# A change to a kernel

A Trainium2 kernel in raw Bass. Each change is traced through the code before it is run; then its result is given, and at the end why.

## The inputs

From the reference program:

~~~python
D_MODEL = 1024
BATCH = 1
SEQ = 256
DEPTH = 1
N_HEADS = 8
HEAD_DIM = 64
ATTN_WIDTH = N_HEADS * HEAD_DIM
KV_RANK = 128
IDX_HEADS = 8
IDX_DIM = 64
TOPK_MAX = 256
Q_BLOCK = 128
CHUNK = 128
GMLP_GROUPS = 4
GMLP_GROUP_DIM = 128
GMLP_WIDTH = GMLP_GROUPS * GMLP_GROUP_DIM
NUM_BUCKETS = 32
MAX_DISTANCE = 128
N_GROUPS = 4
EXPERTS_PER_GROUP = 8
N_EXPERTS = N_GROUPS * EXPERTS_PER_GROUP
TOP_K_INNER = 2
D_FF_EXPERT = 256
EPS = 1e-6
IN_SIZES = (ATTN_WIDTH, KV_RANK, IDX_HEADS * IDX_DIM, IDX_DIM, IDX_HEADS, GMLP_WIDTH, GMLP_WIDTH, D_MODEL, D_MODEL)
IN_COLS = ATTN_WIDTH + KV_RANK + IDX_HEADS * IDX_DIM + IDX_DIM + IDX_HEADS + 2 * GMLP_WIDTH + 2 * D_MODEL
DEPTH_2 = 2
D_RG = D_MODEL
RG_HEADS = 8
RG_HEAD_DIM = D_RG // RG_HEADS
D_ML = D_MODEL
ML_HEADS = 4
ML_HEAD_DIM = D_ML // ML_HEADS
D_MIX = D_RG + D_ML
D_IN = 2 * D_RG + 3 * D_ML
CONV_WIDTH = 4
RG_C = 8.0
ML_CHUNK = 128
_drawn_inputs = setup_inputs
def setup_inputs(seed=0):
    out = dict(first_inputs(seed))
    for name, value in second_inputs(seed + 1).items():
        if name != "x":
            out[name + "_2"] = value
    return out
def setup_inputs(seed=0):
    import zlib
    import numpy as np
    out = dict(_drawn_inputs(seed))
    spreads = {}
    factors = {'kv_norm_g': 4.859,
     'ln_v_g': 8.0,
     'ln_v_b': 8.0,
     'b_spatial': 8.0,
     'norm2_g': 3.461,
     'router_group_b': 3.947,
     'router_expert_b': 3.647,
     'final_norm_g': 5.505,
     'norm_g_2': 8.0,
     'rg_conv_b_2': 6.334,
     'rg_w_a_2': 3.06,
     'rg_b_a_2': 8.0,
     'rg_b_x_2': 8.0,
     'ml_conv_b_2': 8.0,
     'ml_w_if_2': 8.0,
     'ml_norm_g_2': 8.0,
     'final_g_2': 2.854}
    for name, (base, spread) in spreads.items():
        noise = np.random.default_rng([zlib.crc32(name.encode()), seed]).standard_normal(out[name].shape)
        drawn = base * np.exp(spread * noise) if base else spread * noise
        out[name] = __import__('jax').numpy.asarray(drawn.astype(out[name].dtype))
    for name, factor in factors.items():
        out[name] = (out[name] * factor).astype(out[name].dtype)
    return out
~~~

## The kernel

This version passes the check below. Parts that the changes do not touch are left out, as marked.

~~~python
from contextlib import ExitStack
import numpy as np
import concourse.bass as bass
from concourse import mybir
F32 = mybir.dt.float32
ALU = mybir.AluOpType
ACT = mybir.ActivationFunctionType
AX = mybir.AxisListType
P = 128
T = 256
TT = T // P
D = 1024
KB = D // P
HEADS, HD = 8, 64
RANK = 128
TOPK = min(256, T // 4)
BUCKETS = 32
GROUPS, GDIM = 4, 128
EG, EPG = 4, 8
EXPERTS = EG * EPG
FF = 256
EPS = 1e-6
LAYERS = 2
MLH, MLD = 4, 256
TAPS = 4
PAD = TAPS - 1
XW = T + 4
VW = MLD + 1
CW = 256
RING = 6
SLOTS = 64
PAIRS = EXPERTS // 2
BIG = 1e30
MASKED, TAKEN = -1e38, -3e38
SCALE = HD ** -0.5
IDX_SCALE = (8 ** -0.5) * (64 ** -0.5)
C_Q, C_CKV, C_QI, C_KI, C_WI, C_U, C_V, C_GA, C_GB = 0, 512, 640, 1152, 1216, 1224, 1736, 2248, 3272
V_NORM, V_ADA, V_RCW, V_MCW, V_RCB, V_BA, V_BX, V_LAM = 0, 8, 32, 64, 96, 104, 112, 120
OUT_ORDER = ((0, 0), (0, 1), (1, 0), (1, 1), (0, 2), (1, 2), (0, 3), (1, 3))
MIX_BANKS = (7, 4, 0, 1)
ADA_CHUNKS = LAYERS * 3 * D // CW
ADA_LAG = 2
ADA_POOL = 17
LOG1P = [1.0 / k for k in (17, 15, 13, 11, 9, 7, 5, 3)]
class Banks:
    def __init__(self, banks, done, free):
        self.banks, self.done, self.free = banks, done, free
        self.put, self.got, self.names = 0, 0, {}
    def acquire(self, pe, name=None):
        n = self.put
        self.put += 1
        self.names[name] = n + 1
        if n >= len(self.banks):
            pe.wait_ge(self.free, n + 1 - len(self.banks))
        return self.banks[n % len(self.banks)]
    def take(self, eng):
        n = self.got
        self.got += 1
        eng.wait_ge(self.done, n + 1)
        return self.banks[n % len(self.banks)]
    def upto(self, name):
        return self.names[name]
    def bank(self, n):
        return self.banks[(n - 1) % len(self.banks)]
class Chain:
    def __init__(self, eng, sem):
        self.eng, self.sem, self.count = eng, sem, {}
    def skip(self, sem, n):
        self.count[sem.name] = self.count.get(sem.name, 0) + n
    def __call__(self, ins, sem=None):
        sem = sem or self.sem
        n = self.count.get(sem.name, 0) + 1
        self.count[sem.name] = n
        ins.then_inc(sem, 1)
        self.eng.wait_ge(sem, n)
def build(nc, a, out):
    with ExitStack() as ctx:
        def sb(name, shape):
            return ctx.enter_context(nc.sbuf_tensor(name, shape, F32))
        def sem(name):
            return ctx.enter_context(nc.semaphore(name))
        psum = [ctx.enter_context(nc.psum_tensor(f"bank{i}", [P, 512], F32)) for i in range(8)]
# ... lines 83 to 88 left out
        s0, s1, s2, s3, s4 = (sb(f"s{i}", [P, MLH * 2 * VW]) for i in range(5))
        z0, z1, s5, s6, s7 = (sb(n, [P, 2048]) for n in ("z0", "z1", "s5", "s6", "s7"))
        vaug_t = sb("vaug", [P, TT * MLH * VW])
        w4 = sb("w4", [P, 1024])
# ... lines 93 to 101 left out
        colA = sb("colA", [P, 32])
        rowsL = sb("rowsL", [P, LAYERS, P])
        rowsM = sb("rowsM", [16, LAYERS, P])
        colL = sb("colL", [P, LAYERS, P])
        colM = sb("colM", [P, LAYERS, 16])
        small = sb("small", [P, 64])
        rt_b = sb("rt_b", [1, EG + EXPERTS])
        wif = sb("wif", [P, LAYERS, 24, 8])
        bif = sb("bif", [MLH, LAYERS, 2])
        csil = sb("csil", [P, KB])
        adac = sb("adac", [P, LAYERS, 3 * KB])
        allone = sb("allone", [P, P])
        gs = sb("gs", [P, KB])
        n4 = sb("n4", [P, 2, KB])
        lam = sb("lam", [P, 5, LAYERS, KB])
        hb = sb("hb", [P, LAYERS, 2 * KB])
        rsc = sb("rsc", [MLH, 4])
        cols = sb("cols", [P, 4, MLH])
        logit = sb("logit", [P, TT, EG + EXPERTS])
        comb = sb("comb", [P, TT, EXPERTS])
        rt = sb("rt", [P, 128])
        desc = sb("desc", [P, EPG])
        m8 = sb("m8", [P, 8])
        most = ctx.enter_context(nc.sbuf_tensor("most", [P, 1], mybir.dt.int32))
        lneg, labs, lsp, ly, lt = (lam[:, i, :, :] for i in range(5))
        squares = s7[:, :].rearrange("p (t d) -> p t d", t=TT)
        xn = tmp[:, :].rearrange("p (t d) -> p t d", t=TT)
        qT = s0[:, 0:1024].rearrange("p (b t) -> p b t", b=4)
        qiT = s0[:, 1024:2048].rearrange("p (b t) -> p b t", b=4)
        kvT = s1[:, 0:1024].rearrange("p (b t) -> p b t", b=4)
        vnat = s1[:, 1024:2048].rearrange("p (s c) -> p s c", s=TT)
        biasT = s2[:, 0:2048].rearrange("p (h j) -> p h j", h=HEADS)
        idx = s3[:, 0:512].rearrange("p (t s) -> p t s", t=TT)
        maskb = s3[:, 512:1024].rearrange("p (t s) -> p t s", t=TT)
        relu = s3[:, 1024:1536].rearrange("p (b s) -> p b s", b=2)
        sc = s3[:, 1536:2048].rearrange("p (t s) -> p t s", t=TT)
        prob = [[tmp[:, 384 * i:384 * i + P], tmp[:, 384 * i + P:384 * i + 3 * P]] for i in range(2)]
        pT = s4[:, 0:768].rearrange("p (b s q) -> p b s q", b=2, s=3)
        kiT = s4[:, 768:1024]
        cT = s4[:, 1024:1280]
        ckv = s4[:, 1280:1536].rearrange("p (t r) -> p t r", t=TT)
# ... lines 143 to 147 left out
        gv = s5[:, 1024:2048].rearrange("p (t c) -> p t c", t=TT)
        gmT = s6[:, 0:1024].rearrange("p (b t) -> p b t", b=GROUPS)
        oaT = s6[:, 1024:2048].rearrange("p (b t) -> p b t", b=4)
        mgT = s7[:, :].rearrange("p (b t) -> p b t", b=KB)
        mtmp = vaug_t[:, 0:512].rearrange("p (b t) -> p b t", b=2)
        reltab = vaug_t[0:BUCKETS, 512:1024]
# ... lines 154 to 165 left out
        thg = s5[:, 1024:2048].rearrange("p (e n) -> p e n", e=2)
        sg = s6[:, 0:512]
        xg = xn
        hgT = z0[:, 0:KB * P].rearrange("p (b s) -> p b s", b=KB)
# ... lines 170 to 172 left out
        ye = z1[:, 0:D]
        combT = s7[:, 0:512].rearrange("p (q t) -> p q t", q=2)
        pick = mxp[:, 512:1024].rearrange("p (q t s) -> p q t s", q=2, t=TT)
        pickw = mxp[:, 1024:1536].rearrange("p (q t s) -> p q t s", q=2, t=TT)
        slotno = mxp[:, 1536:1536 + SLOTS]
        upto = rxp[:, 512:512 + P]
# ... lines 179 to 185 left out
        def v8(s):
            return s[:, 0:2048].rearrange("p (b t) -> p b t", b=KB)
        rxc, thr, thi, aa, tl = v8(s0), v8(s1), v8(s2), v8(s3), v8(s4)
        zr, zm = v8(z0), v8(z1)
        mc, mqT, mkT = v8(s5), v8(s6), v8(s7)
        mth = v8(tmp)
        mvT = v8(s3)
# ... lines 193 to 206 left out
        relscr = nc.dram_tensor("rel_scratch", (HEADS, 512), F32)
        relscr_ap = relscr.ap() if hasattr(relscr, "ap") else relscr
        diag = bass.AP(relscr_ap.tensor, 0, [[1, P], [512, HEADS], [1, T]])
        def bcast(ap, n):
            return bass.AP(ap.tensor, ap.offset, [[0, P], [1, n]])
        def r8(ap):
            return ap.rearrange("(k p) -> k p", p=P)
        A = Banks(psum[0:4], sem("a_done"), sem("a_free"))
        B = Banks(psum[4:8], sem("b_done"), sem("b_free"))
        slot_full = [sem(f"slot_full{i}") for i in range(RING)]
        chunk_used = sem("chunk_used")
        s_act, s_dve, s_pool = sem("act_step"), sem("dve_step"), sem("pool_step")
        S = {n: sem(n) for n in (
            "x_loaded", "rows_loaded", "small_loaded", "attn_loaded", "rel_loaded", "const_ready", "rowsL_loaded",
            "ssq_ready", "root_wanted", "root_ready", "xn_ready", "relrow_stored", "bias_loaded",
            "relu_used", "idx_masked", "sel_ready", "mask_ready", "sc_ready", "p_ready",
            "prob_ready", "ws_masked", "vln_ready", "mg_ready", "cbc_ready", "csil_ready", "gate_b_loaded",
            "exp_wanted", "exp_ready", "tanh_gate", "silu_ready", "he_ready", "gu_done",
            "gate_done", "down_done", "down_out", "gfin_loaded", "x_stored", "mod_ready", "conv_ready", "rg_gate", "rg_root_wanted",
            "rg_root", "mconv_ready", "mtanh_ready", "mc_ready", "pads_ready", "lf_wanted", "lf_ready",
            "row_wanted", "row_ready", "kw_ready", "hh_ready", "hq_ready",
            "layer_done", "sp_wanted", "sp_ready", "csil_tanh", "ln_loaded",
            "norm2_loaded", "routed", "most_ready", "slots_ready", "gather_done", "gather_ready", "combT_done",
            "combT_ready", "ye_ready", "mixed", "heT_done", "heT_ready", "down_half",
            "rg_done", "ckv_ready", "xg_ready", "ada_summed", "ada_summed_v", "zm_ready", "ident_ready", "ws_loaded")}
        def cols_of(w, c, n=CW):
            return w[:, c:c + n].rearrange("(k p) c -> p k c", p=P)
        w_in = a["w_in"][0]
        chunks = []
        def add(*parts):
            chunks.append(parts)
        full = lambda t: t[:, :].rearrange("p (k c) -> p k c", k=KB)
        def colpart(lo, n):
            return lambda t: full(t)[:, :, lo:lo + n]
        add((colpart(0, 128), cols_of(w_in, C_CKV, 128)), (colpart(128, 64), cols_of(w_in, C_KI, 64)),
            (colpart(192, 64), cols_of(w_in, C_KI, 64)))
        ada_chunks = []
        ada_left = [(l, j) for l in range(LAYERS) for j in range(3 * D // CW)]
        def add_ada(n=1):
            for _ in range(n):
                l, j = ada_left.pop(0)
                ada_chunks.append(len(chunks))
                add((full, cols_of(a["w_ada_2"][l], j * CW)))
# ... lines 250 to 261 left out
        for j in range(4):
            add((full, cols_of(a["w_out"][0], j * CW)))
            if j < 3:
                add_ada(2 if j == 2 else 1)
        assert not ada_left
        first_expert_chunk = len(chunks)
        NB1 = first_expert_chunk
        tail = []
        def addt(*parts):
            tail.append(parts)
        for l in range(LAYERS):
            wi2 = a["w_in_2"][l]
            for j in range(4):
# ... lines 275 to 298 left out
        def ada_done(n):
            return (S["ada_summed"], n + 1) if n < ADA_POOL else (S["ada_summed_v"], n + 1 - ADA_POOL)
        chunk_free = []
        @block.tensor
        def _(pe):
            state = {"n": 0, "free": 0, "ada": 0}
            def chunk(k=None):
                n = state["n"]
                state["n"] += 1
                pe.wait_ge(slot_full[n % RING], fill_value[n])
                return ring[n % RING]
            def tr(dst, src, k=P):
                return pe.transpose(dst, src, ident[0:k, 0:k])
            def transpose_x(ready, tag):
                pe.wait_ge(S["xn_ready"], ready)
                for kb in range(KB):
                    b = B.acquire(pe, f"hT{tag}{kb}")
                    for tt in range(TT):
                        m = tr(b[:, tt * P:(tt + 1) * P], xn[:, tt, kb * P:(kb + 1) * P])
                    m.then_inc(B.done, 1)
            def projT(w, m, rhs, pool, name=None, nk=KB, k0=0, tag=None):
                b = pool.acquire(pe, name)
                for kb in range(nk):
                    if tag:
                        pe.wait_ge(B.free, B.upto(f"hT{tag}{kb}"))
                    mm = pe.matmul(b[:, 0:T], w[:, (k0 + kb) * CW + m * P:(k0 + kb) * CW + (m + 1) * P], rhs[:, kb, :],
                                   start=(kb == 0), stop=(kb == nk - 1))
                mm.then_inc(pool.done, 1)
                return mm
            def used(pool=A, mm=None):
                if mm is None:
                    chunk_free.append((pool.done, pool.put))
                else:
                    state["free"] += 1
                    mm.then_inc(chunk_used, 1)
                    chunk_free.append((chunk_used, state["free"]))
            def ada_job():
                n = state["ada"]
                state["ada"] += 1
                if n < ADA_CHUNKS:
                    state["n"] += 1
                    chunk_free.append(ada_done(n))
                if n >= ADA_LAG:
                    n -= ADA_LAG
                    pe.wait_ge(*ada_done(n))
                    b = A.acquire(pe, f"ada{n}")
                    for m in range(2):
                        mm = pe.matmul(b[:, m:m + 1], adasum[:, n % 3, m * P:(m + 1) * P], allone[:, 0:1],
                                       start=True, stop=True)
                    mm.then_inc(A.done, 1)
# ... lines 349 to 432 left out
            def gate_job():
                if not gate_jobs:
                    return
                j, m = gate_jobs.pop(0)
                if m == 0:
                    gst["w"] = chunk()
                projT(gst["w"], m, hT, A, f"g{2 * j + m}")
                if m == 1:
                    used()
                    ada_job()
# ... lines 443 to 473 left out
            pe.wait_ge(S["vln_ready"], 1)
            pe.wait_ge(S["ln_loaded"], 48)
            pe.wait_ge(A.free, A.upto("wsT"))
            for g in range(GROUPS):
# ... lines 478 to 506 left out
            NR = EG + EXPERTS
# ... lines 508 to 530 left out
            def of_pair(p, k):
                n0 = E0 + k
                return n0 % RING, p * 16 + fill_value[n0]
            def loaded(w):
                pe.wait_ge(slot_full[w[0]], w[1])
                return ring[w[0]]
# ... lines 537 to 552 left out
            def gate_up_own(p):
                pe.wait_ge(S["gather_ready"], p * 2 + 2)
                for c, done in ((0, S["gate_done"]), (1, S["gu_done"])):
                    wt = [full(loaded(of_pair(p, 2 * c + par))) for par in range(2)]
                    for kb in range(KB):
                        for par in range(2):
                            half = slice(par * SLOTS, (par + 1) * SLOTS)
                            mm = pe.matmul(psum[3][half, c * FF:(c + 1) * FF], hgT[:, kb, half], wt[par][:, kb, :],
                                           start=(kb == 0), stop=(kb == KB - 1))
                            if kb == KB - 1:
                                mm.then_inc(done, 1)
# ... lines 564 to 576 left out
            def turn(p):
                pe.wait_ge(S["he_ready"], p + 1)
                for k in range(2):
                    mm = tr(psum[3][:, k * P:(k + 1) * P], he[:, k * P:(k + 1) * P])
                mm.then_inc(S["heT_done"], 1)
            def mix(p, q):
                pe.wait_ge(S["ye_ready"], p * 2 + 2)
                pe.wait_ge(S["combT_ready"], p + 1)
                for r in range(4):
                    if not isinstance(p, int) or p >= 1:
                        pe.wait_ge(S["down_out"], p * 8 + (2 * r - 6))
                    pe.matmul(psum[MIX_BANKS[r]][:, :], combT[:, q, (r // 2) * P:(r // 2 + 1) * P],
                              ye[:, (r % 2) * 512:(r % 2 + 1) * 512], start=True, stop=True) \
                        .then_inc(S["mixed"], 1)
            def pair(p, q):
                gate_up_own(p)
                if not isinstance(p, int) or p >= 1:
                    mix(p - 1, 1 - q)
                turn(p)
                if not isinstance(p, int) or p + 1 < PAIRS:
                    gather(p + 1, 1 - q)
                down_own(p)
# ... lines 599 to 641 left out
            for l in range(LAYERS):
# ... lines 643 to 666 left out
                def out_gate(j):
                    w = full(chunk())
                    for tt in range(TT):
                        b = A.acquire(pe, f"mo{l}{j}{tt}")
                        for kb in range(KB):
                            mm = pe.matmul(b[:, 0:CW], hT[:, kb, tt * P:(tt + 1) * P], w[:, kb, :],
                                           start=(kb == 0), stop=(kb == KB - 1))
                        mm.then_inc(A.done, 1)
                    used()
# ... lines 676 to 679 left out
                def headT(w, src, name):
                    for h in range(MLH):
                        b = A.acquire(pe, f"{name}{l}{h}")
                        for m in range(2):
                            for k in range(2):
                                mm = pe.matmul(b[:, m * T:(m + 1) * T], w[:, 2 * h + k, m * P:(m + 1) * P],
                                               src(2 * h + k), start=(k == 0), stop=(k == 1))
                        mm.then_inc(A.done, 1)
# ... lines 688 to 717 left out
                pe.wait_ge(A.free, A.upto(f"mv{l}3"))
                pe.wait_ge(S["gate_b_loaded"], 16 * 3 * LAYERS)
                b = B.acquire(pe, f"gr{l}")
                for k in range(0, 24, 2):
# ... lines 722 to 732 left out
                def z_job():
                    m = z_left.pop(0)
                    if m % 2 == 0:
                        zst["w"] = chunk()
                    projT(zst["w"], m % 2, hT, A, f"mz{l}{m}")
                    if m % 2:
                        used()
# ... lines 740 to 780 left out
                for n, (kh, j) in enumerate(OUT_ORDER):
# ... lines 782 to 789 left out
                    w = full(chunk())
                    yT = ymT if kh else thr
                    for tt in range(TT):
                        if kh == 0:
# ... lines 794 to 799 left out
                    if kh == 0:
                        used(mm=mm)
                    else:
                        chunk_free.append((A.done, A.upto(f"xo{l}{j}1")))
            assert state["n"] == len(nparts), state
        @block.sync
        def _(sp):
            sp.dma_start(x[:, 0, :], a["x"][0, 0:P, :]).then_inc(S["x_loaded"], 16)
            sp.dma_start(x[:, 1, :], a["x"][0, P:T, :]).then_inc(S["x_loaded"], 16)
            def load_layer_rows():
                for l in range(LAYERS):
                    for row, src in ((V_NORM, r8(a["norm_g_2"][l])), (V_ADA, r8(a["b_ada_2"][l])),
                                     (V_RCW, a["rg_conv_w_2"][l].rearrange("j (k p) -> (j k) p", p=P)),
                                     (V_MCW, a["ml_conv_w_2"][l].rearrange("j (k p) -> (j k) p", p=P)),
                                     (V_RCB, r8(a["rg_conv_b_2"][l])), (V_BA, r8(a["rg_b_a_2"][l])),
                                     (V_BX, r8(a["rg_b_x_2"][l])), (V_LAM, r8(a["rg_lambda_2"][l]))):
                        sp.dma_start(rowsL[row:row + src.shape[0], l, :], src).then_inc(S["rowsL_loaded"], 16)
                    sp.dma_start(rowsM[0:8, l, :], r8(a["ml_conv_b_2"][l])).then_inc(S["rowsL_loaded"], 16)
                    sp.dma_start(rowsM[8:16, l, :], r8(a["ml_norm_g_2"][l])).then_inc(S["rowsL_loaded"], 16)
            def load(n, parts):
                if n >= RING:
                    sp.wait_ge(*chunk_free[n - RING])
                for dst, src in parts:
                    sp.dma_start(dst(ring[n % RING]), src).then_inc(slot_full[n % RING], 16)
            for n, parts in enumerate(chunks):
                load(n, parts)
                if n == 1:
                    load_layer_rows()
            def expert_part(e, kind):
                k = 2 if kind == "w_down" else KB
                return (lambda t: t[:, :].rearrange("p (k c) -> p k c", k=k),
                        a[kind][0, e].rearrange("(k p) c -> p k c", p=P))
            kinds = (("w_gate", S["gate_done"], 1), ("w_up", S["gu_done"], 1), ("w_down", S["down_done"], 4))
            for k, (kind, _, _) in enumerate(kinds):
                for par in range(2):
                    load(E0 + 2 * k + par, [expert_part(par, kind)])
            with sp.Fori(1, PAIRS) as i:
                for k, (kind, used_sem, per_expert) in enumerate(kinds):
                    for par in range(2):
                        n0 = E0 + 2 * k + par
                        sp.wait_ge(used_sem, i * (2 * per_expert) + (par - 1) * per_expert)
                        dst, src = expert_part(i * 2 + par, kind)
                        sp.dma_start(dst(ring[n0 % RING]), src).then_inc(slot_full[n0 % RING], 16)
            for n, parts in enumerate(tail):
                load(L0 + n, parts)
            for tt in range(TT):
                sp.wait_ge(S["layer_done"], LAYERS + tt + 1)
                sp.dma_start(out[0, tt * P:(tt + 1) * P, :], xn[:, tt, :]).then_inc(S["x_stored"], 16)
            sp.wait_ge(S["x_stored"], 32)
        @block.scalar
        def _(act):
            step = Chain(act, s_act)
            f = act.activation
            def roots(n, view):
                act.wait_ge(S["root_wanted"], n)
                step(f(view, view, ACT.Sqrt), S["root_ready"])
            def sumsq():
                for tt in range(TT):
                    step(f(squares[:, tt, :], x[:, tt, :], ACT.Square, accum_out=small[:, tt:tt + 1]), S["ssq_ready"])
            def load_root_table():
                act.wait_ge(S["const_ready"], 1)
                step(f(small[:, 40:41], desc[:, 0:1], ACT.Sqrt))
            def out_copy(dst, n, func=ACT.Copy, **k):
                b = A.take(act)
                step(f(dst, b[:, 0:n], func, **k), A.free)
            ada = {"n": 0}
            def ada_job():
                n = ada["n"] - ADA_LAG
                ada["n"] += 1
                if n >= 0:
                    l, j = divmod(n, 3 * D // CW)
                    out_copy(adac[:, l, 2 * j:2 * j + 2], 2)
            for dst, src in ((rowsA[0:8, :], r8(a["norm1_g"][0])), (rowsA[8:16, :], r8(a["norm2_g"][0])),
                             (rowsA[16:17, :], a["kv_norm_g"]), (rowsA[17:25, :], r8(a["c_2"][0]))):
# ... lines 874 to 876 left out
            act.wait_ge(S["x_loaded"], 32)
            sumsq()
            roots(1, small[:, 2:4])
            act.wait_ge(B.free, B.upto("colA"))
            step(f(csil[:, :], colA[:, 17:25], ACT.Tanh, scale=0.5), S["csil_tanh"])
            for tt in range(TT):
                b = A.take(act)
# ... lines 884 to 888 left out
            roots(2, small[:, 6:8])
            act.wait_ge(S["sp_wanted"], 1)
            step(f(labs, labs, ACT.Exp, scale=-1.0), S["sp_ready"])
            for dst in (qT, qiT):
                for m in range(4):
# ... lines 894 to 919 left out
            def gate_job():
                if gates:
                    t, m = gates.pop(0)
                    out_copy(t[:, m, :], T, ACT.Tanh, scale=0.5)
                    if m % 2:
                        ada_job()
# ... lines 926 to 932 left out
                        if k >= 4:
                            act.wait_ge(A.done, A.upto(f"pT{h - 2}"))
                        step(f(prob[h % 2][tt][:, 0:ns], sc[:, tt, 0:ns], ACT.Exp, bias=rt[:, tt:tt + 1],
                               accum_out=rt[:, 2 + tt:3 + tt]), S["p_ready"])
                gate_job()
                if h >= 1:
                    g = h - 1
                    o = (g % 2) * 64
                    b = A.take(act)
                    step(f(pT[:, g % 2, :, :], b[:, 0:384].rearrange("p (s q) -> p s q", s=3), ACT.Copy), A.free)
                    b = A.take(act)
                    step(f(oaT[o:o + 64, g // 2, :], b[o:o + 64, 0:T], ACT.Copy), A.free)
            for _ in range(8):
                ada_job()
            load_root_table()
            act.wait_ge(B.free, B.upto("xo31"))
            sumsq()
            roots(4, small[:, 2:4])
            act.wait_ge(S["exp_wanted"], 1)
            step(f(rt[:, 8:8 + TT * EG], rt[:, 8:8 + TT * EG], ACT.Exp), S["exp_ready"])
            act.wait_ge(S["exp_wanted"], 2)
            step(f(rt[:, 32:32 + TT * EPG], rt[:, 32:32 + TT * EPG], ACT.Exp), S["exp_ready"])
            for _ in range(ADA_LAG):
                ada_job()
            act.wait_ge(S["most_ready"], 1)
            fullest = act.value_load(most[0:1, 0:1], min_val=0, max_val=T)
            def gathered(p, q):
                for hf in range(2):
                    act.wait_ge(S["gather_done"], p * 2 + (hf + 1))
                    f(hgT[:, 4 * hf:4 * hf + 4, :], psum[hf][:, :].rearrange("p (b s) -> p b s", b=4), ACT.Copy) \
                        .then_inc(S["gather_ready"], 1)
                act.wait_ge(S["combT_done"], p + 1)
                f(combT[:, q, :], psum[2][:, 0:T], ACT.Copy).then_inc(S["combT_ready"], 1)
            def pair(p, q):
# ... lines 967 to 972 left out
                for hf in range(2):
                    if hf == 0:
                        act.wait_ge(S["down_half"], p + 1)
                    else:
                        act.wait_ge(S["down_done"], p * 8 + 8)
                    f(ye[:, hf * 512:(hf + 1) * 512], psum[5 + hf][:, :], ACT.Copy).then_inc(S["ye_ready"], 1)
            def gate_tanh(e, par):
                act.wait_ge(S["gu_done"], e + 1)
                if isinstance(e, int) and e < 2:
                    pass
                else:
                    act.wait_ge(S["he_ready"], e - 1)
                f(thg[:, par, :], psum[par][:, :], ACT.Tanh, scale=0.5).then_inc(S["tanh_gate"], 1)
# ... lines 986 to 997 left out
                with act.Fori(1, EXPERTS // 2) as i:
                    for j in range(2):
                        gate_tanh(i * 2 + j, j)
            load_root_table()
            act.wait_ge(S["down_out"], 4 * EXPERTS)
            sumsq()
            roots(5, small[:, 2:4])
            act.wait_ge(S["xg_ready"], 2)
            for tt in range(TT):
                step(f(squares[:, tt, :], xn[:, tt, :], ACT.Square, accum_out=small[:, 8 + tt:9 + tt]), S["ssq_ready"])
            roots(6, small[:, 10:12])
            for l in range(LAYERS):
                if l == 0:
                    act.wait_ge(S["xg_ready"], 2)
                else:
                    act.wait_ge(S["layer_done"], l)
                    sumsq()
                    roots(6 + 2 * l, small[:, 2:4])
                for hf in range(2):
                    out_copy(gateB[:, hf * 512:(hf + 1) * 512], 512)
                for m in range(KB):
                    out_copy(rxv[:, m, PAD:PAD + T], T)
                for h in range(KB):
                    b = A.take(act)
                    if h == 0:
                        act.wait_ge(S["mod_ready"], l + 1)
                    step(f(thr[:, h, :], b[:, 0:T], ACT.Tanh, scale=0.5, bias=hb[:, l, h:h + 1]))
                    step(f(thi[:, h, :], b[:, T:2 * T], ACT.Tanh, scale=0.5, bias=hb[:, l, KB + h:KB + h + 1]), A.free)
                for h in range(KB):
                    step(f(aa[:, h, :], thr[:, h, :], ACT.Exp, scale=n4[:, 1, h:h + 1], bias=n4[:, 1, h:h + 1]))
                    step(f(tl[:, h, :], thr[:, h, :], ACT.Tanh, scale=n4[:, 0, h:h + 1], bias=n4[:, 0, h:h + 1]),
                         S["rg_gate"])
                def silu_part(dst, th_dst, name):
                    for m in range(KB):
                        b = A.take(act)
                        step(f(dst[:, m, :], b[:, 0:T], ACT.Copy))
                        step(f(th_dst[:, m, :], b[:, 0:T], ACT.Tanh, scale=0.5), A.free)
# ... lines 1035 to 1044 left out
                def out_gate(j):
                    for tt in range(TT):
                        out_copy(oth[:, tt, j * CW:(j + 1) * CW], CW, ACT.Tanh, scale=0.5)
# ... lines 1048 to 1076 left out
                def z_job():
                    m = z_left.pop(0)
                    b = A.take(act)
                    step(f(zm[:, m, :], b[:, 0:T], ACT.Copy))
                    if m >= 2:
                        act.wait_ge(S["zm_ready"], l * KB + m - 1)
                    step(f(zth[m % 2], b[:, 0:T], ACT.Tanh, scale=0.5), A.free)
# ... lines 1084 to 1104 left out
                        if z_left:
                            z_job()
                    if c == 0:
                        for h in range(MLH):
                            for k in range(2):
                                out_copy(caug[:, h, k, :], VW)
                act.wait_ge(S["zm_ready"], (l + 1) * KB)
                step.skip(A.free, 8)
                A.got += 8
                for c in range(TT):
                    for h in range(MLH):
                        act.wait_ge(S["hh_ready"], l * 8 + c * MLH + h + 1)
                        step(f(mth[:, 0, :], hh[:, c, h * MLD:(h + 1) * MLD], ACT.Square,
                               accum_out=small[:, 16 + c * MLH + h:17 + c * MLH + h]), S["ssq_ready"])
                roots(7 + 2 * l, small[:, 24:32])
            act.wait_ge(S["layer_done"], LAYERS)
            sumsq()
            roots(6 + 2 * LAYERS, small[:, 2:4])
        @block.vector
        def _(v):
            step = Chain(v, s_dve)
            tsc, stt, tten = v.tensor_scalar, v.scalar_tensor_tensor, v.tensor_tensor
            roots_n = {"n": 0, "ssq": 0}
            def rstd(dst, src, scale):
                roots_n["n"] += 1
                step(tsc(dst, src, scale, EPS, ALU.mult, ALU.add), S["root_wanted"])
                v.wait_ge(S["root_ready"], roots_n["n"])
                step(v.reciprocal(dst, dst))
            def norm_x():
                roots_n["ssq"] += 2
                v.wait_ge(S["ssq_ready"], roots_n["ssq"])
                rstd(small[:, 2:4], small[:, 0:2], 1.0 / D)
            def take_hT(scale, shift=None):
                for kb in range(KB):
                    b = B.take(v)
                    if shift is None:
                        step(tsc(hT[:, kb, :], b[:, 0:T], scale[:, kb:kb + 1], None, ALU.mult), B.free)
                    else:
                        step(tsc(hT[:, kb, :], b[:, 0:T], scale[:, kb:kb + 1], shift[:, kb:kb + 1], ALU.mult, ALU.add),
                             B.free)
            def log1p(dst, e, y, t):
                step(tsc(t, e, 2.0, None, ALU.add))
                step(v.reciprocal(t, t))
                step(tten(y, e, t, ALU.mult))
                step(tten(t, y, y, ALU.mult))
                step(tsc(dst, t, LOG1P[0], None, ALU.mult))
                for c in LOG1P[1:]:
                    step(stt(dst, dst, c, t, ALU.add, ALU.mult))
                step(stt(dst, dst, 1.0, y, ALU.add, ALU.mult))
                step(tsc(dst, dst, 2.0, None, ALU.mult))
            norm_x()
            for tt in range(TT):
                ins = tsc(xn[:, tt, :], x[:, tt, :], small[:, 2 + tt:3 + tt], None, ALU.mult)
                step(ins, S["xn_ready"]) if tt == 1 else step(ins)
            b = B.take(v)
            step(v.tensor_copy(colA[:, 0:25], b[:, 0:25]), B.free)
            take_hT(colA[:, 0:8])
            v.wait_ge(S["csil_tanh"], 1)
            step(stt(csil[:, :], csil[:, :], 1.0, colA[:, 17:25], ALU.add, ALU.mult))
            step(tsc(csil[:, :], csil[:, :], 0.5, None, ALU.mult), S["csil_ready"])
            v.wait_ge(A.free, A.upto("ckv1"))
            rstd(small[:, 6:8], small[:, 4:6], 1.0 / RANK)
            for tt in range(TT):
                ins = tsc(ckv[:, tt, :], ckv[:, tt, :], small[:, 6 + tt:7 + tt], None, ALU.mult)
                step(ins, S["ckv_ready"]) if tt == 1 else step(ins)
            for l in range(LAYERS):
                b = B.take(v)
                step(v.tensor_copy(colL[:, l, :], b[:, 0:P]))
                step(v.tensor_copy(colM[:, l, :], b[:, P:P + 16]), B.free)
            step(tsc(lneg, colL[:, :, V_LAM:V_LAM + KB], -1.0, None, ALU.mult))
            step(tten(labs, lneg, colL[:, :, V_LAM:V_LAM + KB], ALU.max))
            step(tsc(hb[:, :, :], colL[:, :, V_BA:V_BA + 2 * KB], 0.5, None, ALU.mult), S["sp_wanted"])
            b = B.take(v)
            step(v.tensor_copy(relrow, b[0:HEADS, :]), B.free)
            v.wait_ge(A.free, A.upto("wi"))
            for tt in range(TT):
                ns = (tt + 1) * P
                for h in range(HEADS):
# ... lines 1183 to 1185 left out
                    if h == 0:
                        step(tsc(idx[:, tt, 0:ns], r, wi[:, tt, h:h + 1], None, ALU.mult), S["relu_used"])
                    else:
                        step(stt(idx[:, tt, 0:ns], r, wi[:, tt, h:h + 1], idx[:, tt, 0:ns], ALU.mult, ALU.add),
                             S["relu_used"])
            b = B.take(v)
            step(tsc(cT, b[:, 0:T], colA[:, 16:17], None, ALU.mult), B.free)
            for tt in range(TT):
# ... lines 1194 to 1199 left out
                step(tsc(maskb[:, tt, 0:ns], maskb[:, tt, 0:ns], -1.0, BIG, ALU.add, ALU.mult), S["sel_ready"])
            v.wait_ge(S["sp_ready"], 1)
            log1p(lsp, labs, ly, lt)
            step(stt(lsp, lneg, 0.0, lsp, ALU.max, ALU.add))
# ... lines 1204 to 1208 left out
            rstd(small[:, 12:14], small[:, 12:14], 1.0)
            v.wait_ge(S["ln_loaded"], 48)
            for tt in range(TT):
                step(tsc(gv[:, tt, :], gv[:, tt, :], vst[:, 8 + 2 * tt:9 + 2 * tt], small[:, 12 + tt:13 + tt],
                         ALU.subtract, ALU.mult))
                step(tten(gv[:, tt, :], gv[:, tt, :], lng, ALU.mult))
                ins = tten(gv[:, tt, :], gv[:, tt, :], lnb, ALU.add)
                step(ins, S["vln_ready"]) if tt == 1 else step(ins)
            v.wait_ge(S["mask_ready"], 2)
            for h in range(HEADS):
# ... lines 1219 to 1236 left out
            def ada_sums(count):
                for n in range(ada["n"], ada["n"] + count):
                    c = ada_chunks[n]
                    v.wait_ge(slot_full[c % RING], fill_value[c])
                    v.wait_ge(A.done, A.upto(f"ada{n - 3}"))
                    w, dst = full(ring[c % RING]), adasum[:, n % 3, :]
                    step(tsc(dst, w[:, 0, :], csil[:, 0:1], None, ALU.mult))
                    for kb in range(1, KB):
                        ins = stt(dst, w[:, kb, :], csil[:, kb:kb + 1], dst, ALU.mult, ALU.add)
                        step(ins, S["ada_summed_v"]) if kb == KB - 1 else step(ins)
                ada["n"] += count
# ... lines 1248 to 1271 left out
            NR = EG + EXPERTS
            step(v.tensor_copy(logit[:, :, :], b[:, 0:TT * NR].rearrange("p (t n) -> p t n", t=TT)), B.free)
            v.wait_ge(S["const_ready"], 1)
            def each(t, n):
                return t.unsqueeze(2).broadcast_to([P, TT, n])
            def rt3(c, n):
                return rt[:, c:c + TT * n].rearrange("p (t n) -> p t n", t=TT)
# ... lines 1279 to 1282 left out
            def first_max(onehot, vals, n, t1):
                descs = desc[:, 0:n].unsqueeze(1).broadcast_to([P, TT, n])
                step(v.tensor_reduce(t1, vals, AX.X, ALU.max))
                step(tten(onehot, vals, each(t1, n), ALU.is_equal))
                step(tten(onehot, onehot, descs, ALU.mult))
                step(v.tensor_reduce(t1, onehot, AX.X, ALU.max))
                step(tten(onehot, descs, each(t1, n), ALU.is_equal))
# ... lines 1290 to 1321 left out
            def slots(p, q):
                if not isinstance(p, int) or p >= 2:
                    v.wait_ge(S["combT_done"], p - 1)
                for tt in range(TT):
                    for j in range(2):
                        e = p * 2 + j
                        es = slice(e, e + 1) if isinstance(e, int) else bass.ds(e, 1)
                        js = slice(j * SLOTS, (j + 1) * SLOTS)
                        tsc(pick[:, q, tt, js], slotno, key[:, tt, es], None, ALU.is_equal) \
                            .then_inc(S["slots_ready"], 1)
                        tsc(pickw[:, q, tt, js], slotno, key[:, tt, es], comb[:, tt, es], ALU.is_equal, ALU.mult) \
                            .then_inc(S["slots_ready"], 1)
# ... lines 1334 to 1336 left out
            def act_own(p):
                v.wait_ge(S["tanh_gate"], p + 1)
                stt(sg[:, 0:FF], thgs, 1.0, psum[3][:, 0:FF], ALU.add, ALU.mult).then_inc(S["silu_ready"], 1)
                v.wait_ge(S["silu_ready"], p + 1)
                tten(he, psum[3][:, FF:2 * FF], sg[:, 0:FF], ALU.mult).then_inc(S["he_ready"], 1)
                v.wait_ge(S["he_ready"], p + 1)
            def mix_add(p):
                for r in range(4):
                    v.wait_ge(S["mixed"], p * 4 + (r + 1))
                    if r == 0 and not (isinstance(p, int) and p == 0):
                        v.wait_ge(S["down_out"], p * 8)
                    xs = x[:, r // 2, (r % 2) * 512:(r % 2 + 1) * 512]
                    tten(xs, psum[MIX_BANKS[r]][:, :], xs, ALU.add).then_inc(S["down_out"], 2)
            def pair(p, q):
                act_own(p)
                if not isinstance(p, int) or p >= 1:
                    mix_add(p - 1)
                if not isinstance(p, int) or p + 2 < PAIRS:
                    slots(p + 2, q)
            def gu(e, par):
                v.wait_ge(S["tanh_gate"], e + 1)
                v.scalar_tensor_tensor(sg[:, :], thg[:, par, :], 1.0, psum[par][:, :], ALU.add, ALU.mult) \
                    .then_inc(S["silu_ready"], 1)
                v.wait_ge(S["silu_ready"], e + 1)
                v.tensor_tensor(heT[:, par, :, :], psum[2 + par][:, :].rearrange("p (b t) -> p b t", b=2),
                                sg[:, :].rearrange("p (b t) -> p b t", b=2), ALU.mult).then_inc(S["he_ready"], 1)
                v.wait_ge(S["he_ready"], e + 1)
            def down_add(e):
                for tt in range(TT):
                    for hf in range(2):
                        k = 2 * tt + hf
                        v.wait_ge(S["down_done"], e * 4 + (k + 1))
                        if k == 0 and not (isinstance(e, int) and e == 0):
                            v.wait_ge(S["down_out"], e * 4)
                        xs = x[:, tt, hf * 512:(hf + 1) * 512]
                        v.scalar_tensor_tensor(xs, psum[4 + k][:, :], comb[:, tt, bass.ds(e, 1)] if not isinstance(e, int)
                                               else comb[:, tt, e:e + 1], xs, ALU.mult, ALU.add) \
                            .then_inc(S["down_out"], 1)
# ... lines 1375 to 1384 left out
                def pair_all(p):
                    for par in range(2):
                        gu(p * 2 + par, par)
                    for par in range(2):
                        down_add(p * 2 + par)
# ... lines 1390 to 1393 left out
            def modulation(l):
                mod = adac[:, l, :]
                if l == 0:
                    v.wait_ge(A.free, A.upto(f"ada{ADA_CHUNKS - 1}"))
                step(tten(mod, mod, colL[:, l, V_ADA:V_ADA + 3 * KB], ALU.add))
                step(tten(gdiag, ident[:, :].unsqueeze(1).broadcast_to([P, KB, P]),
                          mod[:, 2 * KB:3 * KB].unsqueeze(2).broadcast_to([P, KB, P]), ALU.mult), S["cbc_ready"])
                step(stt(gs[:, :], mod[:, KB:2 * KB], 1.0, colL[:, l, V_NORM:V_NORM + KB], ALU.add, ALU.mult))
                step(tsc(n4[:, 0, :], lsp[:, l, :], 4.0, None, ALU.mult))
                step(tsc(n4[:, 1, :], lsp[:, l, :], -4.0, None, ALU.mult), S["mod_ready"])
# ... lines 1404 to 1418 left out
            for l in range(LAYERS):
# ... lines 1420 to 1427 left out
                def conv(dst, src, wcol, bcol, m, signal):
                    step(tsc(dst[:, m, :], src[:, m, 0:T], wcol(0, m), bcol(m), ALU.mult, ALU.add))
                    for j in range(1, TAPS):
                        ins = stt(dst[:, m, :], src[:, m, j:j + T], wcol(j, m), dst[:, m, :], ALU.mult, ALU.add)
                        step(ins, signal) if j == TAPS - 1 else step(ins)
                if l == 0:
                    v.wait_ge(S["pads_ready"], 1)
# ... lines 1435 to 1455 left out
                step(stt(thr[:, :, :], thr[:, :, :], 0.5, zr[:, :, :], ALU.mult, ALU.mult), S["rg_done"])
                v.wait_ge(S["gate_b_loaded"], 16 * 3 * LAYERS)
                b = B.take(v)
                for r in range(4):
                    step(v.tensor_copy(rows[:, r, :], b[32 * r:32 * r + MLH, 0:T]), B.free if r == 3 else None)
                for r in range(2):
                    step(stt(rows[:, r, :], rows[:, r, :], bif[:, l, r:r + 1], rows[:, 2 + r, :], ALU.add, ALU.add))
# ... lines 1463 to 1471 left out
                for c in range(TT):
                    cs = slice(c * P, (c + 1) * P)
                    step(v.tensor_tensor_scan(rows[:, 4, cs], rows[:, 3, cs], rows[:, 3, cs],
                                              0.0 if c == 0 else rsc[:, 1:2], ALU.max, ALU.max))
                    if c == 0:
                        step(tten(rsc[:, 1:2], rows[:, 4, P - 1:P], rows[:, 7, P - 1:P], ALU.add))
# ... lines 1478 to 1483 left out
                def z_job():
                    m = z_left.pop(0)
                    v.wait_ge(A.free, A.upto(f"mz{l}{m}"))
                    step(stt(zm[:, m, :], zth[m % 2], 1.0, zm[:, m, :], ALU.add, ALU.mult), S["zm_ready"])
# ... lines 1488 to 1493 left out
                for c in range(TT):
                    for h in range(MLH):
# ... lines 1496 to 1500 left out
                        if c == 0:
                            step(v.tensor_copy(hn[:, :], b[:, 0:VW]), B.free)
                        else:
                            v.wait_ge(A.free, A.upto(f"in{l}{h}"))
                            step(tten(hn[:, :], b[:, 0:VW], inter[:, h % 2, :], ALU.add), B.free)
# ... lines 1506 to 1517 left out
                for c in range(TT):
                    for h in range(MLH):
                        hv = hh[:, c, h * MLD:(h + 1) * MLD]
                        n = 24 + c * MLH + h
                        ins = tsc(hv, hv, small[:, n:n + 1], None, ALU.mult)
                        step(ins, S["hq_ready"]) if (c, h) == (1, MLH - 1) else step(ins)
                for m in range(KB):
                    b = B.take(v)
                    step(stt(ymT[:, m, :], b[:, 0:T], colM[:, l, 8 + m:9 + m], zm[:, m, :], ALU.mult, ALU.mult), B.free)
                for j in range(4):
                    for tt in range(TT):
                        n = A.upto(f"xo{l}{j}{tt}")
                        v.wait_ge(A.done, n)
                        cs = slice(j * CW, (j + 1) * CW)
                        tten(gated[:, tt, :], A.bank(n)[:, 0:CW], gateB[:, cs], ALU.mult).then_inc(A.free, 1)
                        v.wait_ge(A.free, n)
                        ins = tten(x[:, tt, cs], x[:, tt, cs], gated[:, tt, :], ALU.add)
                        step(ins, S["layer_done"]) if (j, tt) == (3, 1) else step(ins)
            norm_x()
            v.wait_ge(S["gfin_loaded"], 32)
            for tt in range(TT):
                step(stt(xn[:, tt, :], x[:, tt, :], small[:, 2 + tt:3 + tt], gfin[:, :], ALU.mult, ALU.mult),
                     S["layer_done"])
        @block.gpsimd
        def _(g):
            step = Chain(g, s_pool)
            step(g.memset(ident[:, :], 0.0))
            step(g.affine_select(out=ident[:, :], in_=ident[:, :], compare_op=ALU.not_equal, fill=1.0, base=0,
                                 pattern=[[-1, P]], channel_multiplier=1), S["ident_ready"])
            g.dma_start(norm2, bcast(a["norm2_g"][0], D)).then_inc(S["norm2_loaded"], 16)
            s = S["small_loaded"]
            NR = EG + EXPERTS
            g.dma_start(wi_w[:, :, :], cols_of(w_in, C_WI, 8)).then_inc(s, 16)
# ... lines 1551 to 1556 left out
            g.dma_start(wsn, a["w_spatial"][0].rearrange("g i j -> i g j")).then_inc(S["ws_loaded"], 16)
            g.dma_start(lng, bcast(a["ln_v_g"][0], 512)).then_inc(S["ln_loaded"], 16)
            g.dma_start(lnb, bcast(a["ln_v_b"][0], 512)).then_inc(S["ln_loaded"], 16)
            g.dma_start(bsp[0:1, :], a["b_spatial"].rearrange("a g i -> a (g i)")).then_inc(S["ln_loaded"], 16)
            step(g.memset(anti[:, :], 0.0))
            step(g.affine_select(out=anti[:, :], in_=anti[:, :], compare_op=ALU.not_equal, fill=1.0 / SCALE,
# ... lines 1563 to 1575 left out
            for k in range(EPG):
                step(g.memset(desc[:, k:k + 1], float(EPG - k)), S["const_ready"] if k == EPG - 1 else None)
            g.wait_ge(B.free, B.upto("relrow"))
            g.dma_start(relscr_ap, relrow).then_inc(S["relrow_stored"], 16)
# ... lines 1580 to 1585 left out
            def ada_sums(count):
                for n in range(ada["n"], ada["n"] + count):
                    c = ada_chunks[n]
                    g.wait_ge(slot_full[c % RING], fill_value[c])
                    if n >= 3:
                        g.wait_ge(A.done, A.upto(f"ada{n - 3}"))
                    w = full(ring[c % RING])
                    step(g.tensor_tensor(w, w, csil[:, :].unsqueeze(2).broadcast_to([P, KB, CW]), ALU.mult))
                    step(g.tensor_tensor(w[:, 0:4, :], w[:, 0:4, :], w[:, 4:8, :], ALU.add))
                    step(g.tensor_tensor(w[:, 0:2, :], w[:, 0:2, :], w[:, 2:4, :], ALU.add))
                    step(g.tensor_tensor(adasum[:, n % 3, :], w[:, 0, :], w[:, 1, :], ALU.add), S["ada_summed"])
                ada["n"] += count
# ... lines 1598 to 1610 left out
            ada_sums(2)
            for l in range(LAYERS):
                g.dma_start(wif[:, l, :, :], a["ml_w_if_2"][l].rearrange("(k p) g -> p k g", p=P)) \
                    .then_inc(S["gate_b_loaded"], 16)
# ... lines 1615 to 1623 left out
            step(g.memset(vaug[:, :, :, MLD:VW], 1.0), S["pads_ready"])
            g.wait_ge(S["layer_done"], LAYERS)
            g.dma_start(gfin[:, :], bcast(a["final_g_2"], D)).then_inc(S["gfin_loaded"], 16)
def bucket_of_distance():
    n = np.maximum(T - 1 - np.arange(512), 0)
    exact = BUCKETS // 2
    nf = np.maximum(n, 1).astype(np.float32)
    large = exact + (np.log(nf / np.float32(exact)) / np.float32(np.log(128 / exact))
                     * np.float32(BUCKETS - exact)).astype(np.int32)
    bucket = np.where(n < exact, n, np.minimum(large, BUCKETS - 1))
    return (np.arange(BUCKETS)[:, None] == bucket[None, :]).astype(np.float32)
def kernel(**inputs):
# ... lines 1636 to 1639 left out
    for name, value in list(inputs.items()) + [("bucket_of_distance", bucket_of_distance())]:
        value = np.ascontiguousarray(value)
        arrays[f"in_{name}"] = value
        args[name] = nc.dram_tensor(f"in_{name}", value.shape, mybir.dt.from_np(value.dtype), kind="ExternalInput").ap()
    out = nc.dram_tensor("out", (1, T, D), F32, kind="ExternalOutput").ap()
# ... lines 1645 to 1648 left out
~~~

## The check

Each version is built for the chip and then run in the instruction-level simulator with its race detector on. The run must end, and the outputs must be finite and agree with the reference within bounds. A version can fail by a data race, a semaphore race, a deadlock, NaN or inf, wrong values, a read of memory that it has not written, or a refusal by the build. The simulator fills memory that was never written with NaN and refuses most reads of bytes that still belong to an earlier tile.

## Change 1, to the kernel above

~~~diff
--- before.py
+++ after.py
@@ -124,7 +124,7 @@
         m8 = sb("m8", [P, 8])
         most = ctx.enter_context(nc.sbuf_tensor("most", [P, 1], mybir.dt.int32))
         lneg, labs, lsp, ly, lt = (lam[:, i, :, :] for i in range(5))
-        squares = s7[:, :].rearrange("p (t d) -> p t d", t=TT)
+        squares = s6[:, :].rearrange("p (t d) -> p t d", t=TT)
         xn = tmp[:, :].rearrange("p (t d) -> p t d", t=TT)
         qT = s0[:, 0:1024].rearrange("p (b t) -> p b t", b=4)
         qiT = s0[:, 1024:2048].rearrange("p (b t) -> p b t", b=4)
@@ -225,7 +225,7 @@
             "gate_done", "down_done", "down_out", "gfin_loaded", "x_stored", "mod_ready", "conv_ready", "rg_gate", "rg_root_wanted",
             "rg_root", "mconv_ready", "mtanh_ready", "mc_ready", "pads_ready", "lf_wanted", "lf_ready",
             "row_wanted", "row_ready", "kw_ready", "hh_ready", "hq_ready",
-            "layer_done", "sp_wanted", "sp_ready", "csil_tanh", "ln_loaded",
+            "layer_done", "tile0_done", "sp_wanted", "sp_ready", "csil_tanh", "ln_loaded",
             "norm2_loaded", "routed", "most_ready", "slots_ready", "gather_done", "gather_ready", "combT_done",
             "combT_ready", "ye_ready", "mixed", "heT_done", "heT_ready", "down_half",
             "rg_done", "ckv_ready", "xg_ready", "ada_summed", "ada_summed_v", "zm_ready", "ident_ready", "ws_loaded")}
@@ -853,8 +853,10 @@
             def roots(n, view):
                 act.wait_ge(S["root_wanted"], n)
                 step(f(view, view, ACT.Sqrt), S["root_ready"])
-            def sumsq():
+            def sumsq(ready=((), ())):
                 for tt in range(TT):
+                    if ready[tt]:
+                        act.wait_ge(*ready[tt])
                     step(f(squares[:, tt, :], x[:, tt, :], ACT.Square, accum_out=small[:, tt:tt + 1]), S["ssq_ready"])
             def load_root_table():
                 act.wait_ge(S["const_ready"], 1)
@@ -945,8 +947,7 @@
             for _ in range(8):
                 ada_job()
             load_root_table()
-            act.wait_ge(B.free, B.upto("xo31"))
-            sumsq()
+            sumsq([(B.free, B.upto(f"xo3{tt}")) for tt in range(TT)])
             roots(4, small[:, 2:4])
             act.wait_ge(S["exp_wanted"], 1)
             step(f(rt[:, 8:8 + TT * EG], rt[:, 8:8 + TT * EG], ACT.Exp), S["exp_ready"])
@@ -1010,8 +1011,7 @@
                 if l == 0:
                     act.wait_ge(S["xg_ready"], 2)
                 else:
-                    act.wait_ge(S["layer_done"], l)
-                    sumsq()
+                    sumsq([(S["tile0_done"], l), (S["layer_done"], l)])
                     roots(6 + 2 * l, small[:, 2:4])
                 for hf in range(2):
                     out_copy(gateB[:, hf * 512:(hf + 1) * 512], 512)
@@ -1117,8 +1117,7 @@
                         step(f(mth[:, 0, :], hh[:, c, h * MLD:(h + 1) * MLD], ACT.Square,
                                accum_out=small[:, 16 + c * MLH + h:17 + c * MLH + h]), S["ssq_ready"])
                 roots(7 + 2 * l, small[:, 24:32])
-            act.wait_ge(S["layer_done"], LAYERS)
-            sumsq()
+            sumsq([(S["tile0_done"], LAYERS), (S["layer_done"], LAYERS)])
             roots(6 + 2 * LAYERS, small[:, 2:4])
         @block.vector
         def _(v):
@@ -1532,7 +1531,7 @@
                         tten(gated[:, tt, :], A.bank(n)[:, 0:CW], gateB[:, cs], ALU.mult).then_inc(A.free, 1)
                         v.wait_ge(A.free, n)
                         ins = tten(x[:, tt, cs], x[:, tt, cs], gated[:, tt, :], ALU.add)
-                        step(ins, S["layer_done"]) if (j, tt) == (3, 1) else step(ins)
+                        step(ins, (S["tile0_done"], S["layer_done"])[tt] if j == 3 else None)
             norm_x()
             v.wait_ge(S["gfin_loaded"], 32)
             for tt in range(TT):
~~~

### Trace

1. The diff, hunk by hunk.
 - `squares` moves from `s7[:, :]` to `s6[:, :]`. The shape stays [128, 2, 1024]: tile 0 takes columns 0..1023 and tile 1 takes 1024..2047.
 - One semaphore, `tile0_done`, joins `S`.
 - `sumsq` takes a pair of optional waits, one per token tile.
 - The call after the first output projection waits per tile on `B.free` at `xo30` and `xo31`.
 - The call at the start of layer l=1 waits on `tile0_done` and then `layer_done`.
 - The call after the last layer does the same with value `LAYERS`.
 - The vector engine's add into `x` at j=3 increments `tile0_done` for tt=0 and `layer_done` for tt=1.

2. Python mechanics. The default `((), ())` gives `ready[0] = ()`, which is false, so the calls `sumsq()` after `x_loaded` and after `down_out` emit no extra wait. The other calls pass two-element tuples, which are true and unpack into `act.wait_ge(sem, n)`. `B.upto` reads names that the tensor block recorded. That block is traced earlier, so a name it records is available.

3. Is `step(ins, X if j == 3 else None)` equivalent for j<3? `Chain.__call__` has `sem = sem or self.sem`, so None selects `s_dve`, as `step(ins)` did. At (3,0) the count for `tile0_done` becomes 1 in layer 0 and 2 in layer 1, and the vector engine waits on that same value. At (3,1) `layer_done` still becomes 1, then 2, and the final loop takes it to 3 and 4. `sp.wait_ge(S["layer_done"], LAYERS + tt + 1)` therefore still sees 3 and 4. Dropping one `s_dve` increment per layer is harmless in the printed code, since `Chain` keeps its own count per semaphore name.

4. Do the new waits have the right values? Layer l=1 asks for `tile0_done` >= 1, which the vector engine's add (3,0) of layer 0 supplies. The last call asks for 2. Each increment is attached to the add itself, so by the Trainium skill's PSUM page it fires on that instruction's completion. All four writes x[:, 0, cs] for j=0..3 precede it, each followed by its own chain wait. Tile 0 is thus complete in all 1024 columns.

5. Can the early read of `x` race? After `tile0_done`, the scalar engine reads `x[:, 0, :]` while the vector engine runs (3,1). That writes `x[:, 1, 768:1024]`, which is disjoint. The read of `x[:, 1, :]` waits for `layer_done`. No overlap remains.

6. Does `xo30` exist, and does its free mean that tile 0 is complete? The first output projection's loop is left out. The printed base used `xo31` as the end of it, and the weight queue runs `for j in range(4)`, so a name of the form xo{j}{tt} fits, with 30 directly before 31. `B` is consumed in order by the vector engine wherever a `B.take` is printed, with the increment on the consuming step. On that reading `B.free` at xo30 covers xo00, xo10, xo20 and xo30. The evacuation lines themselves are left out.

7. Could the accumulator outputs collide? Each call writes `small[:, 0:1]` and `small[:, 1:2]`. Their previous reader is `rstd(small[:, 2:4], small[:, 0:2], ...)` in `norm_x`, finished long before. `norm_x` counts two increments of `ssq_ready` per call, and the diff still emits two. The cumulative waits are unchanged.

8. Could the added waits deadlock? In the scalar stream, the tile 0 square is issued only after tile 0 is ready, where formerly both tiles waited for the later event. The vector engine's progress from (3,0) to (3,1) depends on `A.done`, which is a tensor-engine event, and not on this scalar instruction. No cycle appears.

9. `s6` at the first early call. The old place, `s7`, is `mgT`. With the early start, a tensor-engine matmul for xo31 may still read `mgT` while tile 0 is squared, so `s7` would have been unsafe. `s6` holds `gmT` (0..1023) and `oaT` (1024..2047). Those feed the merge that produces `mgT`, and the output projection reads `mgT`. `xo30` having been evacuated means all of `mgT` exists, so the reads of `gmT` and `oaT` are past. This closes.

10. `s6` at the expert phase. `sg = s6[:, 0:512]` is written and read by the vector engine. The squares after it wait on `down_out` at `4 * EXPERTS` = 128. In the paired path `mix_add` adds 2 x 4 per pair, and 16 pairs give 128; each pair's `he` is consumed before its mix. `sg` is dead by then. The squares of `xn` after `xg_ready` also come later. This closes for the printed views.

11. `s6` at the start of the kernel. The scalar engine squares `x` into `s6` after `x_loaded`, while the gpsimd queue loads `norm2`, `wsn`, `lng`, `lnb` and others with no printed wait. Do any of those lie in `s6`? Their placements are left out. Printed `s6` views are `gmT`, `oaT`, `sg` and `mqT`, all written later. If an early load landed in `s6`, it would race with or be overwritten by the squares. No printed line shows that.

12. `s6` inside the recurrent layers. `mqT = v8(s6)`. Its readers are query-side matmuls, whose results feed `hh`. The vector engine scales `hh`, forms `ymT` from the `B` banks, and only then does the projection with `kh` = 1 run. At `tile0_done`, every `mqT` read has fed something already consumed. The l=0 squares precede the writes of `mqT`.

13. One tensor is still live at `tile0_done`: `yT = ymT if kh else thr`. The last entry of `OUT_ORDER` is (1, 3). Its tt=1 matmuls read `ymT` columns 128..255 of every block while the tile 0 square may write `s6` columns 0..1023. `thr` is `s1`, so it is safe. The definition of `ymT` is left out. If it aliases `s6` there is a data race; if it lies elsewhere, none. `gated`, `gateB` and `x` are live too, and the first two are also unseen.

14. Resources and legality. A scalar activation from SBUF to SBUF is as before, with the same start and shape. `s6` is [P, 2048], so the rearranged view fits exactly. The `S` list plus the pools stays below the 256 semaphores on the core, of which some are reserved. No space is added.

15. Weighing. Semaphore counts, `x` ordering and the printed `s6` lifetimes all close. The riskiest access is the tile 0 square into `s6` during the last projection matmul. For the first projection it is closed by `mgT` being in `s7`; for the layers it rests on the hidden place of `ymT`. The move to a buffer other than the operand's fits the early start. The forecast is a pass, with a data race through an unseen alias as the main alternative.

Verdict before the run: it passes the check (chance of passing: 66 in 100).

### Result

The version passed the check.

## Why change 1 passed

A near version failed with a data race:

~~~text
RaceCondition: Single-core race (core 0)
WRITE(s7) without proper synchronization with prior op READ(s7) which is PE instruction #607, but this WRITE is only synchronized with PE instructions through #606.
Prior Instruction I-894 :  PE Matmult wait:S[b_free]>=53 out=[dt.float32@bank4_set:[[512, 128], [1, 256]]] in=[dt.float32@ring0_set:[[2048, 128], [1, 256]], dt.float32@s7_set+128:[[2048, 128], [1, 128]]] start_tensor_calc=True stop_tensor_calc=False tile_size=(128, 128) tile_position=(0, 0) 
[cut]
~~~

From that version to this one:

~~~diff
--- before.py
+++ after.py
@@ -125,5 +125,5 @@
         most = ctx.enter_context(nc.sbuf_tensor("most", [P, 1], mybir.dt.int32))
         lneg, labs, lsp, ly, lt = (lam[:, i, :, :] for i in range(5))
-        squares = s7[:, :].rearrange("p (t d) -> p t d", t=TT)
+        squares = s6[:, :].rearrange("p (t d) -> p t d", t=TT)
         xn = tmp[:, :].rearrange("p (t d) -> p t d", t=TT)
         qT = s0[:, 0:1024].rearrange("p (b t) -> p b t", b=4)
~~~

The riskiest access is the early square of token tile 0 after the first output projection. It waits on `B.free` for `xo30` alone, so the tensor engine may still be reading `mgT = s7[:, :]` for `xo31`. The line `squares = s6[:, :]` keeps the square out of that operand. The old contents of `s6`, `gmT` and `oaT`, are likely past use by then, since `xo30` already needs the merged `mgT`; the merge lines are left out.

The near version differs in that one line, with `squares` in `s7`. Its message names a `WRITE(s7)` ordered only through PE #606 against a read at #607. The reader takes `s7_set+128`, which is `mgT` block 0, columns 128 to 255: token tile 1. Its wait `b_free>=53` makes it acquisition 57 of a four-bank pool, on bank4. So the wait on the previous group, number 56, covers its matmuls but not this one. The reader is likely the first matmul of `xo31`, and the writer the tile 0 square; neither is named.

In the original kernel the wait for `xo31` protected `s7`. The rule comes from the message: a write needs a wait covering every earlier read of its bytes by another engine.

On a chip. No chip run of this version is shown, and a pass in the simulator leaves that open.

The trace in hindsight. The forecast was right. Step 9 decided it: it names `mgT` in `s7`, the `xo31` matmul and `s6` as the safe place, which is the near version's race. Recounted: 16 pairs times 8 give 128 on `down_out`; `tile0_done` reaches 1 and 2; `layer_done` still ends at 4. Steps 6, 11 and 13 rested on left-out lines: the evacuation of `xo30`, the early load targets and the place of `ymT`. The pass settles these for the simulator: no racing alias of `s6` was reported there. Where `ymT` lies stays unprinted. Step 10 also leans on the unseen place of `he`.

To carry over. When a per-tile wait lets a scratch write start before the last matmul group, check whether that scratch buffer is also an operand of the group still running, and whether the buffer's earlier contents are dead.
